# A change to a kernel

A Trainium2 kernel in raw Bass. Each change is traced through the code before it is run; then its result is given, and at the end why.

## The inputs

From the reference program:

~~~python
D_MODEL = 1024
BATCH = 1
SEQ = 256
DEPTH = 2
POOL_GROUPS = 4
POOL_GROUP_DIM = 64
POOL_WINDOWS = (2, 4, 8, 16)
POOL_DIM = POOL_GROUPS * POOL_GROUP_DIM
ATT_HEADS = 8
HEAD_DIM = 64
ATT_DIM = ATT_HEADS * HEAD_DIM
MOBA_BLOCK = 256
MOBA_TOPK = 3
MOBA_Q_CHUNK = 64
ROPE_THETA = 10000.0
SGU_GROUPS = 4
SGU_GROUP_DIM = 64
SGU_DIM = SGU_GROUPS * SGU_GROUP_DIM
SGU_CHUNK = 128
CONV_DIM = 256
CONV_WIDTH = 31
N_BRANCH = 4
FF_DIM = -(-8 * D_MODEL // (3 * 256)) * 256
IN_DIM = POOL_DIM + 3 * ATT_DIM + 2 * SGU_DIM + 2 * CONV_DIM
EPS = 1e-6
NEG = -1e30
kernel_name = 'hybrid_pool_moba_sgu_conv_gated_block'
_drawn_inputs = setup_inputs
def setup_inputs(seed: int = 0) -> dict:
    key = jax.random.key(seed)
    ks = jax.random.split(key, 32)
    L, D = DEPTH, D_MODEL
    def nrm(k, shape, scale):
        return jax.random.normal(k, shape, jnp.float32) * scale
    x = nrm(ks[0], (BATCH, SEQ, D), 1.0)
    positions = (jax.random.randint(ks[1], (BATCH, 1), 0, 1024) + jnp.arange(SEQ)[None, :]).astype(jnp.int32)
    return {
        'x': x,
        'positions': positions,
        'norm_mix_g': 1.0 + nrm(ks[2], (L, D), 0.05),
        'w_in': nrm(ks[3], (L, D, IN_DIM), D ** -0.5),
        'w_gate': nrm(ks[4], (L, D, N_BRANCH * D), D ** -0.5),
        'b_gate': nrm(ks[5], (L, N_BRANCH * D), 0.1),
        'pool_w': nrm(ks[6], (L, POOL_GROUPS, POOL_GROUP_DIM, POOL_GROUP_DIM), POOL_GROUP_DIM ** -0.5),
        'pool_scale': 1.0 + nrm(ks[7], (L, POOL_DIM), 0.1),
        'sgu_norm_g': 1.0 + nrm(ks[8], (L, SGU_DIM), 0.05),
        'sgu_norm_b': nrm(ks[9], (L, SGU_DIM), 0.02),
        'sgu_w': nrm(ks[10], (L, SGU_GROUPS, SGU_CHUNK, SGU_CHUNK), SGU_CHUNK ** -0.5),
        'sgu_b': 1.0 + nrm(ks[11], (L, SGU_GROUPS, SGU_CHUNK), 0.1),
        'conv_w': nrm(ks[12], (L, CONV_WIDTH, CONV_DIM), CONV_WIDTH ** -0.5),
        'conv_b': nrm(ks[13], (L, CONV_DIM), 0.02),
        'conv_norm_g': 1.0 + nrm(ks[14], (L, CONV_DIM), 0.05),
        'conv_norm_b': nrm(ks[15], (L, CONV_DIM), 0.02),
        'w_proj_a': nrm(ks[16], (L, POOL_DIM, D), POOL_DIM ** -0.5),
        'w_proj_b': nrm(ks[17], (L, ATT_DIM, D), ATT_DIM ** -0.5),
        'w_proj_c': nrm(ks[18], (L, SGU_DIM, D), SGU_DIM ** -0.5),
        'w_proj_d': nrm(ks[19], (L, CONV_DIM, D), CONV_DIM ** -0.5),
        'w_o': nrm(ks[20], (L, D, D), D ** -0.5),
        'norm_ffn_g': 1.0 + nrm(ks[21], (L, D), 0.05),
        'w_ffn_in': nrm(ks[22], (L, D, 2 * FF_DIM), D ** -0.5),
        'w_ffn_out': nrm(ks[23], (L, FF_DIM, D), FF_DIM ** -0.5),
        'final_norm_g': 1.0 + nrm(ks[24], (D,), 0.05),
    }
def setup_inputs(seed=0):
    import zlib
    import numpy as np
    out = dict(_drawn_inputs(seed))
    spreads = {}
    factors = {'sgu_norm_g': 3.877,
     'sgu_norm_b': 8.0,
     'conv_b': 3.351,
     'conv_norm_b': 6.914,
     'conv_norm_g': 3.013}
    for name, (base, spread) in spreads.items():
        noise = np.random.default_rng([zlib.crc32(name.encode()), seed]).standard_normal(out[name].shape)
        drawn = base * np.exp(spread * noise) if base else spread * noise
        out[name] = __import__('jax').numpy.asarray(drawn.astype(out[name].dtype))
    for name, factor in factors.items():
        out[name] = (out[name] * factor).astype(out[name].dtype)
    return out
~~~

## The kernel

This version passes the check below. Parts that the changes do not touch are left out, as marked.

~~~python
from contextlib import ExitStack
import numpy as np
import concourse.bass as bass
from concourse import mybir
ALU = mybir.AluOpType
ACT = mybir.ActivationFunctionType
AX = mybir.AxisListType
F32 = mybir.dt.float32
F32R = mybir.dt.float32r
BF16 = mybir.dt.bfloat16
I32 = mybir.dt.int32
P = 128
# ... lines 13 to 30 left out
U_GATE_D = U_PROJ_A + 5
U_WO = U_GATE_D + 4
U_FFN = U_WO + 4
# ... lines 34 to 36 left out
FF_ITERS = 4
U_LOOP = U_FFN + 2
U_TAIL = U_LOOP + 6 * FF_ITERS
J_TAIL = 1 + 2 * FF_ITERS
ORDER_A = (0, 1, 3, 2)
def gate_of(u):
    if U_GATE <= u < U_PROJ_A:
        i, dp = divmod(u - U_GATE, 4)
        return GATE_BRANCH[i], dp
    if U_GATE_D <= u < U_WO:
        return 3, u - U_GATE_D
    return None
LINE = 16
SLACK = 8 * LINE
def ffn_kind(u):
    if u < U_LOOP:
        return "GU"[u - U_FFN]
    return "O" if u == UNITS - 1 else "GUO"[(u - U_LOOP) % 3]
NARROW, NATURAL = (1, 7), (7, 1)
FFN_OUT = ((7, 5), (6, 6))
def home(l, u):
    if u >= U_FFN and ffn_kind(u) == "O":
        lines = FFN_OUT[l]
    elif u >= U_GATE or W_IN_UNITS[u][0] not in ("sgu_v", "v0", "v1"):
        lines = NARROW
    else:
        lines = NATURAL if W_IN_UNITS[u][0] == "sgu_v" else (0, 0)
    return LINE * lines[0], LINE * lines[1]
ATT = (10, 12, 14, 17)
SCORES_AT = (10, 10, 14, 14)
# ... lines 67 to 80 stand in the diff
BANKS = {b: bank_users(b) for b in range(4)}
FFN_FROM = [len(BANKS[b]) for b in range(4)]
for b in range(4):
    BANKS[b] += [f"ffn{j}" for j in range(b % 2, FF_STEPS, 2)]
# ... lines 85 to 91 stand in the diff
ACT_TAPS = {7: 4, 8: 4, 9: 2, 10: 2, 13: 3, 14: 2, 15: 3, 16: 4, 17: 3, 18: 4}
ROWS = {"pool_scale": (0, 2), "conv_b": (2, 2), "conv_norm_g": (4, 2), "conv_norm_b": (6, 2), "conv_w": (8, 62),
        "b_gate": (70, 32)}
N_ROWS = 102
DVE_CHAIN = 141
POOL_CHAIN_PER_LAYER = 10
TAIL_LINKS = 3
LAST_ORDER = (0, 2, 1, 3)
def spread_sum(l, n):
    return (l, n) != (0, 0)
FFN_BLOCKS = [tuple(range(32 * i // 24, 32 * (i + 1) // 24)) for i in range(24)]
ROWS_OUT = ((slice(0, 512),), (slice(0, 256), slice(256, 512)))
def build(nc, T, out, inv_freq, inv_count):
    L, D, IN_DIM = T["w_in"].shape
    S = T["x"].shape[1]
    FF = T["w_ffn_out"].shape[1]
    KT = D // P
    TT = S // P
    CW = T["conv_w"].shape[1]
    HP = 4
    SCALE = float(HEAD_DIM) ** -0.5
    assert FF == FF_STEPS * UC and UNITS % RING == 0 and U_LOOP % RING == 2
    with ExitStack() as ctx:
        def sb(name, shape, dt=F32):
            return ctx.enter_context(nc.sbuf_tensor(name, shape, dt))
        def sem(name):
            return ctx.enter_context(nc.semaphore(name))
        raw = [sb(f"raw{s}", [P, 8 * UC]) for s in range(RING)]
        w_hi = [sb(f"w_hi{s}", [P, 8 * UC + SLACK], F32R) for s in range(RING)]
        w_lo = [sb(f"w_lo{s}", [P, 8 * UC + SLACK], F32R) for s in range(RING)]
# ... lines 122 to 129 left out
        y_hi = sb("y_hi", [P, 10, S], F32R)
        y_lo = sb("y_lo", [P, 10, S], F32R)
# ... lines 132 to 146 left out
        prob_blocks = [[nc.dram_tensor(f"prob_blocks{l}{hp}", [P, 6 * P], F32).ap() for hp in range(HP)] for l in range(L)]
# ... lines 148 to 197 left out
        banks = ctx.enter_context(nc.psum_tensor("bank", [P, 8, 512], F32))
        bank = [banks[:, b, :] for b in range(8)]
# ... lines 200 to 205 left out
        bank_free = [sem(f"bank_free{b}") for b in range(8)]
# ... lines 207 to 251 left out
        pt_out = [sem(f"pt_out{hp}") for hp in range(HP)]
        pt_in = [sem(f"pt_in{hp}") for hp in range(HP)]
        pv_done = sem("pv_done")
        yhi_ready = sem("yhi_ready")
# ... lines 256 to 300 left out
        def free_at(l, b, what, after=False):
            return l * len(BANKS[b]) + (BANKS[b].index(what) + (2 if after else 1))
# ... lines 303 to 312 left out
        def low(b):
            return bank[b][:, :].rearrange("p (f s) -> p f s", f=2)
# ... lines 315 to 318 left out
        def first_turned(k):
            return low(1)[:, 0, :] if k == 1 else low(4 + k // 2)[:, k % 2, :]
# ... lines 321 to 357 left out
        def _(sp):
# ... lines 359 to 372 left out
            def move_blocks(l, hp):
                sp.wait_ge(blocks_turned, l * HP + hp + 1)
                sp.dma_start(prob_blocks[l][hp], turned[hp % 2]).then_inc(pt_out[hp], 16)
                sp.wait_ge(pt_out[hp], 16 * (l + 1))
                if hp == 1:
                    sp.wait_ge(s_done, (l + 1) * 2 * HP)
# ... lines 379 to 395 left out
            def ffn_load(l, kind, j, slot, use):
# ... lines 397 to 400 left out
                else:
                    load(l, slot, use, down(l, j), n=D)
# ... lines 403 to 422 left out
            for l in range(L):
                for u in range(U_FFN):
# ... lines 425 to 437 left out
                    elif gate_of(u):
                        branch, dp = gate_of(u)
                        load(l, slot, use, cols(T["w_gate"], l, branch * D + dp * UC))
                    elif u in (U_PROJ_A, U_PROJ_C, U_PROJ_D):
                        w = T["w_proj_" + {U_PROJ_A: "a", U_PROJ_C: "c", U_PROJ_D: "d"}[u]]
                        load(l, slot, use, w[l].rearrange("(k p) n -> p k n", p=P), n=D)
                    elif u < U_WO:
                        load(l, slot, use, T["w_proj_b"][l].rearrange("(j k p) n -> j p k n", p=P, k=2)[u - U_PROJ_B],
                             n=D)
                    else:
                        kh, c = divmod(u - U_WO, 2)
# ... lines 449 to 470 left out
        def _(pool):
# ... lines 472 to 510 left out
            for l in range(L):
# ... lines 512 to 544 left out
                for i in range(8):
                    dp = i % 4
                    b, which = (4 + dp, "C") if i < 4 else (dp, "B")
# ... lines 548 to 552 left out
        def _(act):
# ... lines 554 to 561 left out
            def copy(o, i):
                return nc.scalar.activation(o, i, ACT.Copy)
            def split(l, u, use=None):
                slot, use = u % RING, u // RING if use is None else use
                act.wait_ge(raw_full[slot], (l * USES + use + 1) * 16)
                act.wait_ge(w_used[slot], l * USES + use + 1)
                copy(split_parts(l, u, slot)[0], raw[slot][:, :]).then_inc(hi_ready[slot], 1)
# ... lines 569 to 579 left out
            def rms_copy():
                act.wait_ge(rms_done, 1)
                copy(rms_b[:, 0, :], bank[6][:, 0:S]).then_inc(bank_free[6], 1)
            def unit_done(l, u):
                act.wait_ge(w_used[u % RING], l * USES + (u // RING + 2))
            def evac(l, u):
                b = u % 4
                if u < 4:
                    unit_done(l, u)
                    copy(qk[:, 2 * u:2 * u + 2, :], low(b)).then_inc(bank_free[b], 1)
                elif u == 4:
                    unit_done(l, u)
                    act.wait_ge(diag_ready, l + 1)
                    for t in range(TT):
                        last = nc.scalar.activation(zv[:, t, :], low(b)[:, t, :], ACT.Gelu_apprx_tanh,
                                                    scale=rms_t[:, t:t + 1])
                    last.then_inc(bank_free[b], 1)
                elif u == 8:
                    unit_done(l, u)
                    for t in range(TT):
                        nc.scalar.activation(v_sb[:, t, :], bank[V_BANK[t]][:, :], ACT.Copy, scale=rms_t[:, t:t + 1])\
# ... lines 601 to 618 left out
                elif u == U_WO:
                    merged_hi(l, 3)
                elif u in (U_WO + 2, U_WO + 3):
                    if u == U_WO + 2:
# ... lines 623 to 631 left out
            def merged_hi(l, i):
                act.wait_ge(merged_ready, l * 4 + i + 1)
                copy(y_hi[:, 2 * i:2 * i + 2, :], gates[:, 2 * i:2 * i + 2, :]).then_inc(act_hi_ready, 1)
            def tables():
                act.wait_ge(angles_ready, 1)
                nc.scalar.activation(sin_r[:, 0, :], angles[:, 0, :], ACT.Sin)
                nc.scalar.activation(cos_r[:, 0, :], angles[:, 1, :], ACT.Sin).then_inc(table_ready, 1)
            def misc(l, u):
                if l == 0 and 1 <= u < 4:
                    keep_x(3 - u)
                if u == 1 and l > 0:
                    tables()
                if u == 4:
                    if l == 0:
                        act.wait_ge(par_done, 1)
                    else:
                        act.wait_ge(rows_turned, 16)
                    turned_rows = bank[6] if l == 0 else rows_t
                    r0, k = ROWS["conv_w"][0], ROWS["conv_w"][1] + ROWS["b_gate"][1]
                    if l == 0:
                        copy(gains[:, L * KT:2 * L * KT], bank[6][:, N_ROWS:N_ROWS + L * KT])
                    copy(par[:, 0:r0], turned_rows[:, 0:r0])
                    nc.scalar.activation(par[:, r0:r0 + k], turned_rows[:, r0:r0 + k], ACT.Copy, scale=0.5)
                    r0 = ROWS["conv_norm_g"][0]
                    nc.scalar.activation(half_cn[:, :], turned_rows[:, r0:r0 + 4], ACT.Copy, scale=0.5)\
                        .then_inc(bank_free[6], 1)
                    act.wait_ge(bank_free[6], free_at(l, 6, "par", True))
                if u == 3 and l == 0:
                    rms_copy()
                if u == FOLD_AT + 2:
                    act.wait_ge(yc_ready, l + 1)
                    copy(y_hi[:, 6:8, :], yc_f).then_inc(yhi_ready, 1)
                if u == POOL_AT:
                    for b in POOL_BANK:
# ... lines 666 to 673 stand in the diff
                    for i in range(2):
                        b = SCORE_BANK[hp] + i
                        scores = bank[b][:, 0:3 * P].rearrange("p (c b k) -> p c b k", c=3, k=32)
                        for q, cs in enumerate((slice(0, 1), slice(1, 3))):
                            c = 2 * q + i
                            last = nc.scalar.activation(head_blocks(probs, i)[:, cs, :, :], scores[:, cs, :, :], ACT.Exp,
                                                        scale=SCALE, bias=nmx[:, c:c + 1], accum_out=den[:, c:c + 1])
                        last.then_inc(bank_free[b], 1)
                if u - 1 in ATT:
                    hp = ATT.index(u - 1)
                    act.wait_ge(rden_ready, l * HP + hp + 1)
                    for i in range(2):
                        for q, cs in enumerate((slice(0, 1), slice(1, 3))):
                            c = 2 * q + i
                            o = head_blocks(probs, i)[:, cs, :, :]
                            last = nc.scalar.activation(o, o, ACT.Copy, scale=rden[:, c:c + 1])
                    last.then_inc(probs_ready, 1)
                if u == 23:
                    act.wait_ge(conv_in, 64 * (l + 1))
                    for f in range(2):
                        nc.scalar.activation(yd_f[:, f, :].rearrange("p (t a x) -> p t a x", t=TT, a=4),
                                             conv_t.rearrange("p (a f t x) -> p f t a x", a=4, f=2, t=TT)[:, f, :, :, :],
                                             ACT.Identity, scale=half_cn[:, f:f + 1], bias=half_cn[:, 2 + f:3 + f])\
                            .then_inc(yd_scaled, 1)
                    act.wait_ge(yd_scaled, 2 * (l + 1))
                    nc.scalar.activation(swish_t[:, :, :], yd_f[:, :, :], ACT.Tanh).then_inc(swish_ready, 1)
                if u == 24:
                    act.wait_ge(yd_ready, l + 1)
                    copy(y_hi[:, 8:10, :], yd_f[:, :, :]).then_inc(yhi_ready, 1)
                if u in ACT_TAPS:
# ... lines 704 to 713 left out
            def pool_out(l):
                act.wait_ge(pool_done, l + 1)
                for f in range(2):
                    c = ROWS["pool_scale"][0] + f
                    nc.scalar.activation(ya_f[:, f, :], bank[POOL_BANK[f]][:, 0:S], ACT.Copy, scale=par[:, c:c + 1])\
                        .then_inc(bank_free[POOL_BANK[f]], 1)
            def ffn_silu(l, odd, nth):
                act.wait_ge(bank_free[odd], l * len(BANKS[odd]) + (nth + (FFN_FROM[odd] + 2)))
                nc.scalar.activation(ff_g, ff_g, ACT.Silu).then_inc(silu_done, 1)
            def ffn_hi(l, odd, nth):
                b = 2 + odd
                act.wait_ge(bank_free[b], l * len(BANKS[b]) + (nth + (FFN_FROM[b] + 2)))
                copy(ff_hi[:, odd, :, :], ff_a).then_inc(ffhi_ready, 1)
            def quarter(u, i):
                act.wait_ge(quarter_in[u][i] if i < 3 else raw_full[u], 16)
                act.wait_ge(w_used[u], 1)
                copy(split_parts(0, u, u, UC)[0][:, 2 * i:2 * i + 2, :], kview(raw[u])[:, 2 * i:2 * i + 2, :])\
# ... lines 731 to 737 left out
            def first_rows():
                def w_row(k):
                    return copy(split_parts(0, 0, 0, UC)[0][:, k, :], kview(raw[0])[:, k, :])
# ... lines 741 to 748 left out
            def unit2_halves():
# ... lines 750 to 752 left out
                copy(hi[:, 0:4, :], kview(raw[2])[:, 0:4, :]).then_inc(half_hi, 1)
                act.wait_ge(raw_full[2], 16)
                copy(hi[:, 4:8, :], kview(raw[2])[:, 4:8, :]).then_inc(hi_ready[2], 1)
            act.wait_ge(pre_const, 4)
            copy(junk[:, 0, 0:1], ones[:, 0:1])
# ... lines 758 to 765 left out
            def keep_x(i):
                copy(x_res[:, 2 * i:2 * i + 2, :], low(4 + i)).then_inc(bank_free[4 + i], 1)
            def first_norm():
                for i in range(4):
                    act.wait_ge(act_lo_ready, i + 1)
                    nc.scalar.activation(sq[:, 2 * i:2 * i + 2, :], low(4 + i), ACT.Square).then_inc(sq_done, 1)
                keep_x(3)
            first_norm()
            for l in range(L):
                if l > 0:
                    split(l, 0)
                    split(l, 1)
# ... lines 778 to 781 left out
                    split(l, 2)
                for u in range(U_FFN):
# ... lines 784 to 788 left out
                    if not urgent:
                        split(l, u + 3)
                    evac(l, u)
                    misc(l, u)
                    if urgent:
                        split(l, u + 3)
                    if l == 0 and u == 3:
                        tables()
                split(l, U_FFN + 3)
                ffn_silu(l, 0, 0)
                ffn_hi(l, 0, 0)
                def ffn_unit(l, base_u, use0, it, c):
                    ahead = c + 2
                    split(l, base_u + ahead, use0 + ((base_u + ahead) // RING - base_u // RING))
# ... lines 803 to 812 left out
            def last_square(n):
# ... lines 814 to 818 left out
                nc.scalar.activation(junk[:, dp, :], bank[4 + dp][:, :], ACT.Square, accum_out=ssq[:, dp:dp + 1])\
                    .then_inc(ssq_ready, 1)
            def root(t):
                act.wait_ge(ssq_ready, 2 * t + 2)
                act.wait_ge(base_ready, t + 1)
                nc.scalar.activation(st[:, 4 + t:5 + t], ssq[:, 2 + t:3 + t], ACT.Sqrt, scale=1.0 / D,
# ... lines 825 to 841 left out
        def _(pe):
# ... lines 843 to 848 left out
            def bank_wait(l, b, what):
                pe.wait_ge(bank_free[b], free_at(l, b, what))
            def unit(l, u, b, a_hi=act_hi, a_lo=act_lo):
                slot = u % RING
                hi, lo = split_parts(l, u, slot, UC)
                for f in range(2):
                    fs = slice(f * P, f * P + P)
                    for k in range(KT):
                        last = mm3(low(b)[:, f, :], hi[:, k, fs], lo[:, k, fs], a_hi[:, k, :], a_lo[:, k, :],
                                   k == 0, k == KT - 1)
                last.then_inc(w_used[slot], 1)
            def unit_pair(l, u, b, ks, halves=range(2)):
                (hi, lo), a_hi, a_lo = split_parts(l, u, u % RING, UC), act_hi, act_lo
                for f in halves:
                    fs = slice(f * P, f * P + P)
                    for k in ks:
                        last = mm3(low(b)[:, f, :], hi[:, k, fs], lo[:, k, fs], a_hi[:, k, :], a_lo[:, k, :],
# ... lines 866 to 872 left out
            def unit_natural(l, u, b):
                slot = u % RING
                hi, lo = split_parts(l, u, slot, UC)
                for t in range(TT):
                    ts = slice(t * P, t * P + P)
                    for k in range(KT):
                        o = low(b)[:, t, :]
# ... lines 880 to 883 left out
            def unit_tokens(l, u, half, out_banks):
                slot = u % RING
                hi, lo = split_parts(l, u, slot, 512)
                for t in range(TT):
                    ts, o = slice(t * P, t * P + P), bank[out_banks[t]][:, :]
# ... lines 889 to 894 left out
            def unit_wo(l, u, kh, c):
                slot = u % RING
                hi, lo = split_parts(l, u, slot, 512)
                for f in range(4):
                    fs = slice(f * P, f * P + P)
                    for k in range(4):
                        kk = 4 * kh + k
                        last = mm3(low(2 * c + f // 2)[:, f % 2, :], hi[:, k, fs], lo[:, k, fs], y_hi[:, kk, :],
                                   y_lo[:, kk, :], kk == 0 and f % 2 == 0, kk == KT - 1, skip=True)
# ... lines 904 to 906 left out
            def last_rows(l, u, b0, in_hi, in_lo, first, last_k, done=None, order=range(4)):
                slot = u % RING
                hi, lo = split_parts(l, u, slot, D)
                for nth, dp in enumerate(order):
                    h, t = divmod(dp, 2)
                    ts, cs, o = slice(t * P, t * P + P), slice(512 * h, 512 * h + 512), bank[b0 + dp][:, :]
# ... lines 913 to 922 left out
            def unit_rows(l, u, b0, in_hi, in_lo, first, last_k, done=None, order=range(4), free=None):
                slot = u % RING
                hi, lo = split_parts(l, u, slot, D)
                for nth, dp in enumerate(order):
                    if free is not None:
                        bank_wait(free[0], b0 + dp, free[1])
                    for f in range(2):
                        fs = slice((2 * dp + f) * P, (2 * dp + f + 1) * P)
                        for k in range(2):
                            last = mm3(low(b0 + dp)[:, f, :], hi[:, k, fs], lo[:, k, fs], in_hi[:, k, :],
# ... lines 933 to 936 left out
            def norm_stat(l, n):
                b, what = (7, "stat1") if n == 0 else (4, "stat2")
                bank_wait(l, b, what)
                pe.wait_ge(ssum_ready, l * 2 + (n + 1))
                if spread_sum(l, n):
                    nc.tensor.matmul(bank[b][:, 0:S], ones[:, :], sq[:, 0, :], start=True, stop=True)\
                        .then_inc(stat_done, 1)
                    return
                for t in range(TT):
                    last = nc.tensor.matmul(bank[b][:, t:t + 1], sq[:, 0, t * P:t * P + P], ones[:, 0:1],
                                            start=True, stop=True)
                last.then_inc(stat_done, 1)
            def norm_rms():
                bank_wait(0, 6, "R1")
                pe.wait_ge(diag_ready, 1)
                for t in range(TT):
                    last = nc.tensor.matmul(bank[6][:, t * P:t * P + P], ones[:, :], diag[:, t, :], start=True, stop=True)
                last.then_inc(rms_done, 1)
            def turn_conv(l):
                bank_wait(l, 5, "cT1")
                pe.wait_ge(conv_tap, l * CW + CW)
                pe.wait_ge(conv_tap2, l * CW + CW)
                for t in range(TT):
                    for f in range(2):
                        last = nc.tensor.transpose(bank[5][:, t * 256 + f * P:t * 256 + (f + 1) * P],
                                                   conv_a[:, f, t * P:(t + 1) * P], ident[:, :])
                last.then_inc(ct1_done, 1)
            def misc(l, u):
                if u == 4 and l == 0:
                    pe.wait_ge(rows_in[0], 16 * len(ROWS))
                    bank_wait(0, 6, "par")
                    pe.wait_ge(ffn_gain_in, 16)
                    both = slice(0, N_ROWS + L * KT)
                    nc.tensor.transpose(bank[6][:, both], rows[both, :], ident[both, both])\
                        .then_inc(par_done, 1)
                if u == 1 + (l == 0):
                    norm_stat(l, 0)
                if u == 3 and l == 0:
                    norm_rms()
                for hp in [hp for hp in range(HP) if SCORES_AT[hp] == u]:
                    b = SCORE_BANK[hp]
                    if hp == 0:
                        pe.wait_ge(rope_ready, l * 4 + 4)
                    for i in range(2):
                        bank_wait(l, b + i, f"S{hp}")
                    for i in range(2):
                        h = slice(64 * i, 64 * i + 64)
                        nc.tensor.matmul(bank[b + i][:, 0:P], qk[h, hp, 0:P], qk[h, 4 + hp, 0:P], start=True,
                                         stop=False, skip_group_check=True)
                    for i in range(2):
                        h = slice(64 * i, 64 * i + 64)
                        nc.tensor.matmul(bank[b + i][:, P:3 * P], qk[h, hp, P:2 * P], qk[h, 4 + hp, :],
                                         start=False, stop=True, skip_group_check=True).then_inc(s_done, 1)
                if u == FOLD_AT:
                    bank_wait(l, FOLD_BANK, "F")
                    pe.wait_ge(vn_ready, l + 1)
                    if l == 0:
                        pe.wait_ge(mats_back, 16 * 4)
                    else:
                        pe.wait_ge(mats_turned, 16)
                    for g in range(4):
                        for t in range(TT):
                            c0 = (g // 2) * S + t * P
                            last = nc.tensor.matmul(bank[FOLD_BANK][64 * (g % 2):64 * (g % 2) + 64, c0:c0 + P],
                                                    zv[:, t, g * 64:(g + 1) * 64], wsT[:, g, :], start=True, stop=True)
# ... lines 1002 to 1011 stand in the diff
                        last = nc.tensor.matmul(o[:, P:S], v_sb[:, 1, c0:c0 + HEAD_DIM], keys[:, 2, :, :],
                                                start=False, stop=True, skip_group_check=True)
                    last.then_inc(pv_done, 1)
                if u == POOL_AT:
                    for b in POOL_BANK:
                        bank_wait(l, b, "pool")
                    pe.wait_ge(pooled_ready, l + 1)
                    for f in range(2):
                        for h in range(2):
                            r, c = slice(64 * (h ^ f), 64 * (h ^ f) + 64), slice(64 * h, 64 * h + 64)
                            last = nc.tensor.matmul(bank[POOL_BANK[f]][c, 0:S], pool_w[r, f, c], pooled[r, f, :],
                                                    start=True, stop=True)
                    last.then_inc(pool_done, 1)
                if u == 21:
                    turn_conv(l)
            def ffn_in(l, u, use, b, nth):
                slot = u % RING
                weights(l, slot, use)
                pe.wait_ge(bank_free[b], l * len(BANKS[b]) + (nth + (FFN_FROM[b] + 1)))
                unit(l, u, b)
            def ffn_out(l, u, use, even, j, first=False, last_unit=False):
                slot = u % RING
                weights(l, slot, use)
                pe.wait_ge(fflo_ready, l * FF_STEPS + (j + 1))
                if first:
                    for b in range(4, 8):
                        pe.wait_ge(bank_free[b], free_at(l, b, {4: "stat2"}.get(b, "D"), True))
                e, done = 0 if even else 1, ydp_done if last_unit else None
                if l < L - 1:
# ... lines 1041 to 1044 left out
            def proj(l, u):
                which, k0, b0, ready = {U_PROJ_A: ("A", 0, 0, 1), U_PROJ_C: ("C", 6, 4, 1), U_PROJ_B: ("B", 2, 0, 2),
                                        U_PROJ_B + 1: ("B", 4, 0, 2), U_PROJ_D: ("D", 8, 4, 3)}[u]
                pe.wait_ge(ylo_ready, l * 3 + ready)
                first, complete = u != U_PROJ_B + 1, u != U_PROJ_B
                unit_rows(l, u, b0, y_hi[:, k0:k0 + 2, :], y_lo[:, k0:k0 + 2, :], first, complete,
                          done=pj_done if complete and which != "D" else None,
                          order=ORDER_A if which == "A" else range(4), free=(l, which) if first else None)
            def warm(n):
                for _ in range(n):
                    nc.tensor.matmul(bank[3][:, 0:P], zeros[:, :], zeros[:, :], start=True, stop=True)
            def first_x(i):
                pe.wait_ge(x_in[i], 16)
                for f in (1, 0):
                    for t in range(TT):
                        k = 2 * i + f
                        last = nc.tensor.transpose(low(4 + i)[:, f, t * P:(t + 1) * P], x_nat[:, t, k * P:(k + 1) * P],
# ... lines 1062 to 1078 left out
            nc.tensor.transpose(bank[0][:, 0:L * KT], gain_rows[0:L * KT, :], ident[0:L * KT, 0:L * KT])\
# ... lines 1080 to 1101 left out
            for l in range(L):
                for u in range(U_WO):
# ... lines 1104 to 1106 left out
                    if u == 7:
                        for t in range(TT):
                            bank_wait(l, V_BANK[t], f"unit{7 + t}")
                    elif u != 8 and (u < U_PROJ_A or u >= U_GATE_D):
                        bank_wait(l, u % 4, f"unit{u}")
# ... lines 1112 to 1122 left out
                for j in range(4):
                    u, (kh, c) = U_WO + j, divmod(j, 2)
# ... lines 1125 to 1162 left out
        def _(dve):
# ... lines 1164 to 1188 left out
            def split(l, u, use=None):
                slot, use = u % RING, u // RING if use is None else use
                hi, lo = split_parts(l, u, slot)
                dve.wait_ge(hi_ready[slot], l * USES + use + 1)
                V.tensor_tensor(lo, raw[slot][:, :], hi.bitcast(F32), ALU.subtract).then_inc(lo_ready[slot], 1)
            def x_update(l, n, i):
                xv = x_res[:, 2 * i:2 * i + 2, :]
                if n == 0:
                    V.tensor_tensor(xv, low(4 + i), xv, ALU.add).then_inc(x_ready, 1)
                else:
                    V.scalar_tensor_tensor(xv, low(i), 0.5, xv, ALU.mult, ALU.add).then_inc(x_ready, 1)
# ... lines 1200 to 1217 left out
            def norm_scale(l, n):
                b, what = (7, "stat1") if n == 0 else (4, "stat2")
                dve.wait_ge(stat_done, l * 2 + (n + 1))
                if spread_sum(l, n):
                    v, tmp, bits = sq[:, 2, :], sq[:, 3, :], sq[:, 4, :].bitcast(I32)
                    V.tensor_scalar(v, bank[b][:, 0:S], 1.0 / D, EPS, ALU.mult, ALU.add).then_inc(bank_free[b], 1)
# ... lines 1224 to 1232 left out
                V.tensor_scalar(st[:, 0:2], bank[b][:, 0:2], 1.0 / D, EPS, ALU.mult, ALU.add).then_inc(bank_free[b], 1)
# ... lines 1234 to 1238 left out
            def scaled(out, b, l):
                return V.tensor_tensor(out, low(b), rms_b[:, :, :].to_broadcast([P, 2, S]), ALU.mult)
            def unit_done(l, u):
                dve.wait_ge(w_used[u % RING], l * USES + (u // RING + 2))
            def lo_of(o_lo, src, o_hi, count, l):
                dve.wait_ge(yhi_ready, l * 7 + count)
                return V.tensor_tensor(o_lo, src, o_hi.bitcast(F32), ALU.subtract)
# ... lines 1246 to 1258 left out
            def misc(l, u):
                if u - 2 in ATT:
                    hp = ATT.index(u - 2)
                    dve.wait_ge(probs_ready, l * HP + hp + 1)
                    if l and hp == 0:
                        dve.wait_ge(conv_out, 16 * l)
                    if l or hp > 1:
                        dve.wait_ge(pt_out[(hp + 2) % HP], 16 * (l + (hp > 1)))
# ... lines 1267 to 1272 left out
                        dve.wait_ge(table_ready, l + 1)
                        link(l, V.tensor_tensor(cos_r[:, :, :], cos_r[:, :, :], rms_b[:, :, :], ALU.mult))
                        link(l, V.tensor_tensor(sin_r[:, :, :], sin_r[:, :, :], rms_b[:, :, :], ALU.mult))
                    r, dst = swapped[:, 2 * i:2 * i + 2, :], qk[:, 2 * i:2 * i + 2, :]
                    dve.wait_ge(swap_in[i], l * 64 + 64)
                    V.tensor_tensor(r, r, sin_r[:, :, :].to_broadcast([P, 2, S]), ALU.mult)
                    link(l, V.tensor_tensor(dst, dst, cos_r[:, :, :].to_broadcast([P, 2, S]), ALU.mult))
                    V.tensor_tensor(dst, dst, r, ALU.add).then_inc(rope_ready, 1)
                if u == 5:
                    unit_done(l, 5)
                    scaled(glu_t[:, :, :], 1, l).then_inc(bank_free[1], 1)
                if u == 6:
                    dve.wait_ge(glu_ready, l + 1)
                    link(l, V.scalar_tensor_tensor(glu_t[:, :, :], glu_t[:, :, :], 1.0,
                                                   rms_b[:, :, :].to_broadcast([P, 2, S]), ALU.add, ALU.mult))
                    unit_done(l, 6)
                    V.tensor_tensor(conv_h[:, :, 32:32 + S], glu_t[:, :, :], low(2), ALU.mult)\
                        .then_inc(bank_free[2], 1)
                    dve.wait_ge(bank_free[2], free_at(l, 2, "unit6", True))
                if u == 9:
                    unit_done(l, 9)
                    scaled(zu, 1, l).then_inc(bank_free[1], 1)
                if u == 10:
                    unit_done(l, 10)
                    scaled(xa[:, :, PAD:PAD + S], 2, l).then_inc(bank_free[2], 1)
                if u - 1 in ATT:
                    hp = ATT.index(u - 1)
                    for i in range(2):
                        b = SCORE_BANK[hp] + i
                        dve.wait_ge(bank_free[b], free_at(l, b, f"S{hp}", True))
# ... lines 1303 to 1308 stand in the diff
                        link(l, V.bn_stats(bn6[:, t, :], zv[:, t, :]))
                        V.memset(st[:, 14:15], 0.0)
                        link(l, V.bn_aggr(mv[:, t, :], bn6[:, t, :]))
                    link(l, V.tensor_scalar(st[:, 8:10], mv[:, :, 1], EPS, None, ALU.add))
                    rsqrt(l, st[:, 10:12], st[:, 8:10], st[:, 12:14], ist[:, 2:4])
                    for t in range(TT):
                        link(l, V.tensor_scalar(zv[:, t, :], zv[:, t, :], mv[:, t, 0:1], st[:, 10 + t:11 + t],
                                                ALU.subtract, ALU.mult))
                    dve.wait_ge(mats_seen, l + 1)
                    link(l, V.tensor_tensor(zv[:, :, :], zv[:, :, :],
                                            ln_g[:, :].unsqueeze(1).to_broadcast([P, TT, 256]), ALU.mult))
                    V.tensor_tensor(zv[:, :, :], zv[:, :, :],
                                    ln_b[:, :].unsqueeze(1).to_broadcast([P, TT, 256]), ALU.add).then_inc(vn_ready, 1)
                if u == FOLD_AT:
                    dve.wait_ge(f_done, l + 1)
                    for f in range(2):
                        last = V.tensor_tensor(yc_f[:, f, :].rearrange("p (t s) -> p t s", t=TT),
                                               bank[FOLD_BANK][:, f * S:(f + 1) * S].rearrange("p (t s) -> p t s", t=TT),
                                               sgu_bias[:, f:f + 1, :].to_broadcast([P, TT, P]), ALU.add)
                    last.then_inc(bank_free[FOLD_BANK], 1)
                if u in ATT:
                    hp = ATT.index(u)
                    dve.wait_ge(s_done, l * 2 * HP + 2 * hp + 2)
                    b = SCORE_BANK[hp]
                    own = banks[:, b:b + 2, :].rearrange("p b (q k) -> p b q k", q=2)[:, :, :, 0:P]
                    link(l, V.tensor_tensor(own, own, causal[:, :].unsqueeze(1).unsqueeze(1).to_broadcast([P, 2, 2, P]),
                                            ALU.add))
                    V.tensor_reduce(mx[:, 0:2], banks[:, b:b + 2, 0:P], AX.X, ALU.max)
                    link(l, V.tensor_reduce(mx[:, 2:4], banks[:, b:b + 2, P:3 * P], AX.X, ALU.max))
                    V.tensor_scalar(nmx[:, :], mx[:, :], -SCALE, None, ALU.mult).then_inc(nmx_ready, 1)
# ... lines 1339 to 1341 left out
                    V.tensor_tensor(yc_f, yc_f, zu[:, :, :], ALU.mult).then_inc(yc_ready, 1)
                if u == FOLD_AT + 3:
                    lo_of(y_lo[:, 6:8, :], yc_f, y_hi[:, 6:8, :], 1, l)
                if u == POOL_AT + 1:
                    lo_of(y_lo[:, 0:2, :], ya_f, y_hi[:, 0:2, :], 2, l).then_inc(ylo_ready, 1)
                    dve.wait_ge(ylo_ready, l * 3 + 1)
                    dve.sem_inc(params_free, 1)
                if u == 21:
                    dve.wait_ge(ct1_done, l + 1)
                    nat = bank[5][:, :].rearrange("p (t c) -> p t c", t=TT)
                    for t in range(TT):
                        link(l, V.bn_stats(bn6[:, t, :], nat[:, t, :]))
                        V.memset(st[:, 14:15], 0.0)
                        link(l, V.bn_aggr(mv[:, t, :], bn6[:, t, :]))
                    link(l, V.tensor_scalar(st[:, 8:10], mv[:, :, 1], EPS, None, ALU.add))
                    rsqrt(l, st[:, 10:12], st[:, 8:10], st[:, 12:14], ist[:, 2:4])
                    for t in range(TT):
                        last = V.tensor_scalar(conv_q.rearrange("p (q f t x) -> p t f q x", q=4, f=2, t=TT)[:, t, :, :, :],
                                               nat[:, t, :].rearrange("p (f q x) -> p f q x", f=2, q=4),
                                               mv[:, t, 0:1], st[:, 10 + t:11 + t], ALU.subtract, ALU.mult)
                    last.then_inc(bank_free[5], 1)
                    dve.wait_ge(bank_free[5], free_at(l, 5, "cT1", True))
                    dve.wait_ge(pt_in[2], 16 * PT_DMAS * (l + 1))
                    V.transpose(conv_turned, conv_q).then_inc(conv_turned_ready, 1)
                if u == 24:
                    dve.wait_ge(swish_ready, l + 1)
                    V.scalar_tensor_tensor(yd_f[:, :, :], swish_t[:, :, :], 1.0, yd_f[:, :, :], ALU.add, ALU.mult)\
                        .then_inc(yd_ready, 1)
                if u == 25:
                    lo_of(y_lo[:, 8:10, :], yd_f[:, :, :], y_hi[:, 8:10, :], 7, l).then_inc(ylo_ready, 1)
# ... lines 1372 to 1380 stand in the diff
            def gate_in(l, u):
                branch, dp = gate_of(u)
                k = branch * KT + 2 * dp
                unit_done(l, u)
                scaled(gates[:, k:k + 2, :], u % 4, l).then_inc(bank_free[u % 4], 1)
            def gated(which, dp, b, o):
                k = {"A": 0, "B": 1, "C": 2, "D": 3}[which] * KT + 2 * dp
                return V.scalar_tensor_tensor(o, gates[:, k:k + 2, :], 1.0, low(b), ALU.add, ALU.mult)
            def merge(l, u):
                if u in (U_PROJ_A, U_PROJ_C, U_PROJ_B + 1):
                    nth, which, b0 = {U_PROJ_A: (0, "A", 0), U_PROJ_C: (1, "C", 4), U_PROJ_B + 1: (2, "B", 0)}[u]
                    if which == "A":
                        dve.wait_ge(gate_ready, l * 16 + 12)
                    for i, dp in enumerate(ORDER_A if which == "A" else range(4)):
                        if i < 3:
                            dve.wait_ge(pj_done, l * 9 + (3 * nth + i + 1))
                        else:
                            unit_done(l, u)
                        b, m = b0 + dp, gates[:, 2 * dp:2 * dp + 2, :]
                        tmp = mtmp[:, dp % 2, :].rearrange("p (f s) -> p f s", f=2)
                        if which == "A":
                            gated(which, dp, b, m).then_inc(bank_free[b], 1)
                        else:
                            i = 4 * (nth - 1) + dp
                            if i >= 1:
                                dve.wait_ge(madd_done, l * 8 + i)
                            gated(which, dp, b, tmp).then_inc(bank_free[b], 1)
                if U_GATE_D <= u < U_WO:
                    i = u - U_GATE_D
# ... lines 1410 to 1413 left out
                if u == U_WO:
                    merged_lo(l, 3)
                if u == U_WO + 2:
# ... lines 1417 to 1422 left out
                if u == U_WO + 3:
                    dve.wait_ge(tile_done, l * 2 + 2)
                    x_update(l, 1, 2)
                    split(l, u + 2)
# ... lines 1427 to 1432 left out
            def merge_d(l, i):
# ... lines 1434 to 1436 left out
                gated("D", i, b, g).then_inc(bank_free[b], 1)
                dve.wait_ge(bank_free[b], free_at(l, b, "D", True))
                V.tensor_tensor(m, m, g, ALU.add).then_inc(merged_ready, 1)
            def merged_lo(l, i):
                dve.wait_ge(act_hi_ready, l * 12 + (4 + i + 1))
                ks = slice(2 * i, 2 * i + 2)
                V.tensor_tensor(y_lo[:, ks, :], gates[:, ks, :], y_hi[:, ks, :].bitcast(F32), ALU.subtract)\
# ... lines 1444 to 1447 left out
            def ffn_up(l, slot, use, odd, j):
# ... lines 1449 to 1452 left out
                V.tensor_tensor(ff_a, ff_g, low(2 + odd), ALU.mult).then_inc(bank_free[2 + odd], 1)
# ... lines 1454 to 1470 left out
            def add_x(l, u, t):
                dve.wait_ge(w_used[u % RING], l * USES + (u // RING + 2))
                dve.wait_ge(x_turned, 16 * TT)
                for h in range(2):
                    o = bank[4 + 2 * h + t][:, :]
                    V.tensor_tensor(o, o, x_nat[:, t, 512 * h:512 * h + 512], ALU.add).then_inc(x_added, 1)
            dve.wait_ge(pre_pe, 1)
            V.tensor_copy(gains[:, 0:L * KT], bank[0][:, 0:L * KT]).then_inc(gains_ready, 1)
# ... lines 1479 to 1542 left out
                    chain(V.scalar_tensor_tensor(angles[:, :, :], turns, -c, rest, ALU.mult, ALU.add))
                    rest = angles[:, :, :]
                chain(V.tensor_scalar(angles[:, 0, :], angles[:, 0, :], 3.1415925, -3.1415925, ALU.min, ALU.max))
                chain(V.tensor_scalar(angles[:, 1, :], angles[:, 1, :], 0.5 * np.pi, 3.1415925, ALU.add, ALU.min))
                V.tensor_scalar(angles[:, 1, :], angles[:, 1, :], -3.1415925, None, ALU.max).then_inc(angles_ready, 1)
            unit2_halves()
            for i in range(1, 4):
                square_sum(0, 0, i)
            for l in range(L):
                if l > 0:
                    split(l, 0)
                    for i in range(4):
                        y_wait(l, i)
                        x_update(l, 0, i)
                        if i >= 1:
                            xg_lo(l, 0, i - 1)
                    xg_lo(l, 0, 3)
                    split(l, 1)
                    for i in range(1, 4):
                        square_sum(l, 0, i)
                    split(l, 2)
                for u in range(U_FFN):
                    if u == 1:
                        norm_scale(l, 0)
                    if l == 0 and u == 2:
                        position_steps()
                    if l == 0 and u == 3:
                        reduce_angles()
                    if l == 0 and u == 4:
                        dve.wait_ge(tri_ready, 1)
# ... lines 1573 to 1579 stand in the diff
                split(l, U_FFN + 3)
                ffn_up(l, (U_FFN + 1) % RING, (U_FFN + 1) // RING, 0, 0)
                ffn_lo(l, True, 0)
                def ffn_unit(l, base_u, use0, it, c):
                    ahead = c + 2
                    split(l, base_u + ahead, use0 + ((base_u + ahead) // RING - base_u // RING))
                    use, slot = use0 + ((base_u + c) // RING - base_u // RING), (base_u + c) % RING
                    j = it * 2 + (c // 3 + 1)
                    if c % 3 == 0:
                        ffn_gate(l, slot, use, 1 - c // 3)
                    if c % 3 == 1:
                        ffn_up(l, slot, use, 1 - c // 3, j)
                    if c % 3 == 2:
                        ffn_lo(l, c == 5, j)
                if l < L - 1:
                    dve.wait_ge(rows_in[l + 1], 16 * len(ROWS))
                    dve.wait_ge(tri_ready, l + 2)
                    dve.wait_ge(f_done, l + 1)
                else:
                    dve.wait_ge(x_ready, x_at(l, 1, 3))
                for it in range(FF_ITERS):
                    for c in range(6):
                        ffn_unit(l, U_LOOP, it * 2 + U_LOOP // RING, it, c)
                        for n_block in FFN_BLOCKS[6 * it + c]:
                            if l < L - 1:
                                turn_params(n_block)
                            else:
                                turn_x(n_block)
                for c in range(5):
                    if l == L - 1 and c % 3 == 0:
# ... lines 1610 to 1616 left out
            def by_gain(t):
                dve.wait_ge(ssq_ready, 2 * t + 1)
                V.tensor_tensor(quarter_of(o_nat, t), bank[4 + t][:, :], g_fin[:, 0:512], ALU.mult)\
                    .then_inc(times_g, 1)
            def base(t):
                V.tensor_scalar(st[:, t:t + 1], ssq[:, t:t + 1], 1.0 / D, EPS, ALU.mult, ALU.add).then_inc(base_ready, 1)
            def newton(t):
# ... lines 1624 to 1626 left out
                V.scalar_tensor_tensor(v, ssq[:, 2 + t:3 + t], 1.0 / D, st[:, t:t + 1], ALU.mult, ALU.add)
# ... lines 1628 to 1631 left out
            def rows_out(t):
                for cs in ROWS_OUT[t]:
                    V.scalar_tensor_tensor(quarter_of(o_nat, 2 + t)[:, cs], bank[6 + t][:, cs], st[:, 2 + t:3 + t],
# ... lines 1635 to 1647 left out
def kernel(**inputs):
# ... lines 1649 to 1654 left out
    for name in _INS:
        a = _np.ascontiguousarray(inputs[name])
        arrays[f"in_{name}"] = a
        T[name] = nc.dram_tensor(f"in_{name}", a.shape, _mybir.dt.from_np(a.dtype), kind="ExternalInput").ap()
    S = inputs["x"].shape[1]
# ... lines 1660 to 1674 left out
~~~

## The check

Each version is built for the chip and then run in the instruction-level simulator with its race detector on. The run must end, and the outputs must be finite and agree with the reference within bounds. A version can fail by a data race, a semaphore race, a deadlock, NaN or inf, wrong values, a read of memory that it has not written, or a refusal by the build. The simulator fills memory that was never written with NaN and refuses most reads of bytes that still belong to an earlier tile.

## Change 1, to the kernel above

~~~diff
--- before.py
+++ after.py
@@ -67,14 +67,14 @@
 SCORE_BANK = (4, 6, 4, 6)
 FOLD_BANK = 0
 PV_AT = 21
-PV_BANK = (3, 7, 4, 6)
+PV_BANK = (7, 7, 4, 6)
+PV_HALF = (0, 1, 0, 0)
 PT_DMAS = 4
 FOLD_AT, POOL_AT, POOL_BANK = 10, 14, (1, 0)
 def bank_users(b):
     if b >= 4:
         return []
     users = [(u, f"unit{u}") for u in range(U_PROJ_A) if u % 4 == b]
-    users += [(PV_AT, f"PV{hp}") for hp in range(4) if PV_BANK[hp] == b]
     users += [(POOL_AT, "pool")] if b in POOL_BANK else []
     users += [(FOLD_AT, "F")] if b == FOLD_BANK else []
     return [what for _, what in sorted(users)] + ["A", "B", f"unit{U_GATE_D + b}"]
@@ -85,7 +85,7 @@
 BANKS[4] = ["S0", "S2", "PV2", "C", "D", "stat2"]
 BANKS[5] = ["S0", "S2", "cT1", "C", "D"]
 BANKS[6] = ["R1", "par", "S1", "S3", "PV3", "C", "D"]
-BANKS[7] = ["stat1", "S1", "S3", "PV1", "C", "D"]
+BANKS[7] = ["stat1", "S1", "S3", "PV01", "C", "D"]
 TAPS = {7: 1, 9: 1, 11: 2, 12: 1, 13: 3, 14: 1, 15: 4, 16: 3, 17: 3, 18: 4, 19: 4, 20: 4}
 POOL_TAPS_FIRST = 8
 CONV_BUFS = 4
@@ -666,8 +666,8 @@
                         act.wait_ge(bank_free[b], free_at(l, b, "pool", True))
                     copy(y_hi[:, 0:2, :], ya_f).then_inc(yhi_ready, 1)
                 for hp in range(HP) if u == PV_AT else ():
-                    act.wait_ge(pv_done, l * HP + hp + 1)
-                    copy(y_hi[:, 2 + hp, :], bank[PV_BANK[hp]][:, 0:S]).then_inc(yhi_ready, 1)
+                    act.wait_ge(pv_done, l * HP + max(hp, 1) + 1)
+                    copy(y_hi[:, 2 + hp, :], low(PV_BANK[hp])[:, PV_HALF[hp], :]).then_inc(yhi_ready, 1)
                 if u in ATT:
                     hp = ATT.index(u)
                     act.wait_ge(nmx_ready, l * HP + hp + 1)
@@ -1002,10 +1002,11 @@
                     last.then_inc(f_done, 1)
                 for hp in range(HP) if u == PV_AT else ():
                     b = PV_BANK[hp]
-                    bank_wait(l, b, f"PV{hp}")
+                    if hp != 1:
+                        bank_wait(l, b, "PV01" if hp == 0 else f"PV{hp}")
                     pe.wait_ge(pt_in[hp], 16 * PT_DMAS * (l + 1))
                     for i in range(2):
-                        o = bank[b][64 * i:64 * i + 64, :]
+                        o = low(b)[64 * i:64 * i + 64, PV_HALF[hp], :]
                         keys, c0 = head_blocks(probsT[hp], i), (2 * hp + i) * HEAD_DIM
                         nc.tensor.matmul(o[:, 0:S], v_sb[:, 0, c0:c0 + HEAD_DIM], keys[:, 0:2, :, :],
                                          start=True, stop=False, skip_group_check=True)
@@ -1303,6 +1304,8 @@
                     V.reciprocal(rden[:, :], den[:, :]).then_inc(rden_ready, 1)
                 if gate_of(u) and u < U_PROJ_A:
                     gate_in(l, u)
+                if u == PV_AT + 1:
+                    split(l, PV_AT + 3)
                 if u == 8:
                     dve.wait_ge(bank_free[0], free_at(l, 0, "unit4", True))
                     for t in range(TT):
@@ -1372,9 +1375,11 @@
                 if u in TAPS:
                     w0 = sum(TAPS[v] for v in TAPS if v < u)
                     conv_taps(l, w0, w0 + TAPS[u])
-                for hp in {PV_AT: (0,), PV_AT + 1: (1, 2, 3)}.get(u, ()):
+                for hp in range(HP) if u == PV_AT + 1 else ():
                     b = PV_BANK[hp]
-                    lo_of(y_lo[:, 2 + hp, :], bank[b][:, 0:S], y_hi[:, 2 + hp, :], 3 + hp, l).then_inc(bank_free[b], 1)
+                    last = lo_of(y_lo[:, 2 + hp, :], low(b)[:, PV_HALF[hp], :], y_hi[:, 2 + hp, :], 3 + max(hp, 1), l)
+                    if hp > 0:
+                        last.then_inc(bank_free[b], 1)
                     if hp == HP - 1:
                         dve.wait_ge(bank_free[b], free_at(l, b, f"PV{hp}", True))
                         dve.sem_inc(ylo_ready, 1)
@@ -1573,7 +1578,7 @@
                         V.transpose(mat_turns, ws_nat[:, :, :].rearrange("p g s -> p (g s)")).then_inc(mats_blocked, 1)
                     misc(l, u)
                     merge(l, u)
-                    if u != U_WO + 2:
+                    if u not in (PV_AT, U_WO + 2):
                         split(l, u + 3)
                 norm_scale(l, 1)
                 ffn_gate(l, U_FFN % RING, U_FFN // RING, 0)
~~~

### Trace

1. Hunks in order.
 - Hunk 1: `PV_BANK` goes from (3, 7, 4, 6) to (7, 7, 4, 6). `PV_HALF` is new, and `bank_users` loses the PV entry, so only `BANKS[3]` gets shorter, by "PV0".
 - Hunk 2: `BANKS[7]` renames "PV1" to "PV01" and keeps length 6.
 - Hunk 3 (ACT): the copy waits for `pv_done` at `max(hp, 1) + 1` and reads `low(PV_BANK[hp])[:, PV_HALF[hp], :]`.
 - Hunk 4 (PE): there is no `bank_wait` for hp 1, and the output is a half bank.
 - Hunk 5 (DVE): `split(l, PV_AT + 3)` at u = 22, inside `misc`.
 - Hunk 6 (DVE): all four `lo_of` run at u = 22, the `yhi_ready` count becomes `3 + max(hp, 1)`, and hp 0 gives no `bank_free` increment.
 - Hunk 7 (DVE): the trailing split is skipped at u = 21.

2. Shapes on PE. `low(b)` is [128, 2, 256], so `low(b)[64*i:64*i+64, PV_HALF[hp], :]` is [64, 256]. `o[:, 0:S]` has 256 columns and `o[:, P:S]` has 128, the same as with the old [64, 512] slice. hp 0 takes columns 0–255 of bank 7 and hp 1 takes columns 256–511; hp 2 and hp 3 keep half 0 of banks 4 and 6. The output start partitions 0 and 64 are as before. The operands are legal.

3. Does the `start=True` of PV1 spoil PV0? On the Trainium skill's PSUM page a first matmul clears the written bits over the whole bank in the quadrants it touches, but not the data. It only hurts a group that is still accumulating.
 The order is hp 0 i 0 (start, then add), hp 0 i 1 (start, then add), hp 1 i 0, hp 1 i 1. By hp 1 i 0, both PV0 groups have issued their last matmul, and matmuls complete in program order. Nothing adds to half 0 afterwards. `unit` works the same way, with f = 0 finished before f = 1 starts in the same bank. Within hp 0, i 0 and i 1 lie in different quadrants. The numbers stay intact.

4. Can ACT read bank 7 while PE writes it? The two would share bank and quadrant, which is a collision even in disjoint columns. For l = 0, hp 0 waits `pv_done` ≥ 2 and hp 1 also waits ≥ 2. `last.then_inc(pv_done, 1)` follows each hp, so 2 means that PV1 has finished. hp 2 waits 3 and hp 3 waits 4. For l = 1 the values are 6, 6, 7, 8. PE then moves to banks 4 and 6. `max(hp, 1)` is the line that separates them.

5. Can DVE read bank 7 while ACT still reads it? The per-layer `yhi_ready` order on ACT is yc at u = 12 (1), pool at 14 (2), PV0..PV3 at 21 (3 to 6), yd at 24 (7). `lo_of` for hp 0 waits 3 + 1 = 4, so both ACT copies from bank 7 are done. hp 1 waits 4, hp 2 waits 5 (bank 4) and hp 3 waits 6 (bank 6). Base `l * 7` fits seven increments. The engines are kept apart on every bank.

6. Bank 7 counts. `free_at(l, 7, "PV01")` is 6l + 4, and the list is stat1, S1, S3, PV01, C, D. One increment must come from PV01: hp 0 gives none and hp 1 gives one. "C" then waits 6l + 5, met by hp 1's instruction. Could hp 0's read of half 0 still be running then? VectorE is a strict FIFO, and hp 0's instruction stands before hp 1's; the fold code likewise puts one increment on the last of two reads of its bank. Closed. "PV2" and "PV3" still exist in `BANKS[4]` and `BANKS[6]`, and hp 3's closing wait `free_at(l, b, "PV3", True)` finds its name.
 hp 1 writes with no bank wait of its own. It needs the same bank freed by S3, which hp 0's wait on the same queue already covers.

7. Bank 3 counts. The one increment from the old hp 0 `lo_of` is gone, and so is the "PV0" entry. `free_at`, `FFN_FROM` and `len(BANKS[b])` are all derived from the list, so layer 1 and the FFN steps shift together. "A" on bank 3 now follows the last gate unit there, which `gate_in` frees. Printed waits on bank 3 use `free_at` or `len`. Some consumers are left out; the printed ones agree.

8. Unit arithmetic. `ylo_ready` gets its second count from `dve.sem_inc(ylo_ready, 1)` at u = 22, between u = 15 and u = 25. The U_PROJ_B units wait `ready` 2, and the first projection waits 1. The order of the three increments is unchanged.

9. Is unit 24 split once, in time? At u = 21 `u not in (PV_AT, U_WO + 2)` skips it; at u = 22 `misc` does `split(l, 24)`, then the trailing `split(l, 25)`. Slots follow `u % RING`, and per slot the order of `lo_ready` increments is unchanged. Is u = 22 always visited? The loop is `range(U_FFN)`, so it is, in both layers. The write into `w_lo` is gated by `hi_ready`, which ACT gives only after `w_used` of the slot's earlier use.

10. Deadlock suspicion: split 24 now follows `gate_in(l, 22)` if 22 is a gate unit, hence PE's unit 22. PE reaches unit 22 after `misc(l, 21)`, which needs `pt_in[0..3]` and the conv taps. Is this a new dependence for SP, whose load into split 24's slot would need that split? Before the change, split 24 stood after DVE's `dve.wait_ge(ct1_done, l + 1)` at u = 21, and `turn_conv` stands behind the PV loop on PE, so all `pt_in` were already required. The added requirement is unit 22: its weights were split at DVE u = 19, and its bank was freed by an earlier unit. ACT's half of split 24 needs only `raw_full` and `w_used`. ACT's PV copies need only PE. No cycle appears. The SP order around u = 21 is left out, but the earlier dependence already covers the transposed blocks.

11. Moving hp 0's `lo_of` later: `y_lo[:, 2, :]` is read by PE after `ylo_ready` 2, which follows hp 3's completion wait, and DVE runs hp 0 to hp 2 before hp 3. `conv_turned` at u = 21 does not depend on it. The old u = 21 `lo_of` waited on ACT; removing that wait only loosens DVE there.

12. Weighing. No count, name, shape or order disagrees. The riskiest access is the sharing of bank 7 by PE, ACT and DVE; it is closed by `max(hp, 1) + 1` on `pv_done` and `3 + max(hp, 1)` on `yhi_ready`. What remains is unseen lines that might name "PV0" or "PV1" or count bank 3 by hand. The forecast is a pass.

Verdict before the run: it passes the check (chance of passing: 90 in 100).

### Result

The version passed the check.

## Why change 1 passed

A near version failed with a data race:

~~~text
PsumBankConflict: PSUM bank conflict (core 0): DVE READ(bank) and the earlier Activation READ(bank) both use PSUM bank 7, partitions 0-31, and nothing orders them: the earlier instruction is Activation instruction #159 and engine DVE is only synchronized with Activation instructions through #158.
Prior Instruction I-1240 : ACT Activation wait:S[pv_done]>=2 out=[dt.float32r@y_hi_set+768:[[2560, 128], [1, 256]]] in=[dt.float32@bank_set+3840:[[4096, 128], [1, 256]], 0, 1, 0] func=ActivationFunctionType.Copy  update:S[yhi_ready]++1
[cut]
~~~

From that version to this one:

~~~diff
--- before.py
+++ after.py
@@ -1378,5 +1378,5 @@
                 for hp in range(HP) if u == PV_AT + 1 else ():
                     b = PV_BANK[hp]
-                    last = lo_of(y_lo[:, 2 + hp, :], low(b)[:, PV_HALF[hp], :], y_hi[:, 2 + hp, :], 3 + hp, l)
+                    last = lo_of(y_lo[:, 2 + hp, :], low(b)[:, PV_HALF[hp], :], y_hi[:, 2 + hp, :], 3 + max(hp, 1), l)
                     if hp > 0:
                         last.then_inc(bank_free[b], 1)
~~~

The change puts PV0 and PV1 in halves of one bank through `PV_BANK = (7, 7, 4, 6)` and `PV_HALF = (0, 1, 0, 0)`. The likeliest break was two engines in bank 7 at once on different columns. The deciding rule is on the Trainium skill's PSUM page: engines collide by bank and 32-partition quadrant, two reads included, whatever the columns. The checker's message applies the same rule.

Two counts keep it right. On `pv_done`, `max(hp, 1) + 1` holds ACT's first copy until PE has finished both PV groups. On `yhi_ready`, `3 + max(hp, 1)` holds DVE's first `lo_of` until 4, so both ACT copies are done.

The near version used `3 + hp`, so hp 0 waited for 3, the PV0 copy alone. Its message names ACT instruction #159, waiting `pv_done` at 2, writing `y_hi_set+768` (row 3, hence hp 1) and reading `bank_set+3840`, which is 7·512 + 256, half 1 of bank 7. DVE was synchronized only through #158, so nothing ordered its bank 7 read after that copy. The DVE instruction is not printed; it is likely hp 0's `lo_of`. The final line makes that wait 4.

On a chip. No chip run of this version is shown, and a pass in the simulator leaves that open.

The trace in hindsight. The forecast was right. Step 5 decided it: the per-layer order 1 (yc), 2 (pool), 3 to 6 (PV), 7 (yd) recounts correctly, and hp 0's wait of 4 covers both bank 7 copies, the very wait the near version lacked. Step 4 closes the PE–ACT pair with `pv_done` at 2, 2, 3, 4, then 6, 6, 7, 8. Step 10 leaned on left-out SP, PE and ACT lines, and step 7 on unseen bank 3 consumers. The pass settles both doubts for the check: no deadlock came from the later split of unit 24, and no bank 3 count broke.

To carry over. When two results are packed into halves of one PSUM bank, check that each engine's first access waits for the previous engine's last access to the whole bank, reads against reads included, and not only for its own half.
